# A change to a kernel

A Trainium2 kernel in raw Bass. Each change is traced through the code before it is run; then its result is given, and at the end why.

## The inputs

From the reference program:

~~~python
D_MODEL = 1024
BATCH = 1
SEQ = 512
DEPTH = 2
N_MIXERS = 2
N_MLA_LAYERS = (DEPTH + 1) // 2
N_DIL_LAYERS = DEPTH // 2
MLA_HEADS = 16
MLA_NOPE = 64
MLA_ROPE = 32
MLA_QK = MLA_NOPE + MLA_ROPE
MLA_V = 64
Q_LORA = 3 * D_MODEL // 8
KV_LORA = D_MODEL // 4
MLA_IN = Q_LORA + KV_LORA + MLA_ROPE
ROPE_THETA = 10000.0
Q_BLOCK = 128
DIL_GROUPS = ((128, 1), (512, 4), (2048, 16))
N_DIL_GROUPS = len(DIL_GROUPS)
DIL_HEADS = 16
DIL_HEAD_DIM = 64
DIL_IN = N_DIL_GROUPS * 3 * DIL_HEADS * DIL_HEAD_DIM
N_BUCKETS = 32
MAX_DISTANCE = 1024
D_FF = 4 * D_MODEL
N_MOD = 6
EPS = 1e-6
N_EVEN = (DEPTH + 1) // 2
N_ODD = DEPTH // 2
D_MIX = D_MODEL
A_DK = 128
A_DV = 128
A_WIDTH = D_MIX // 2
A_HEADS = A_WIDTH // A_DK
A_IN = 5 * A_WIDTH
HGRN_CHUNK = 32
B_DH = 64
B_WIDTH = D_MIX - A_WIDTH
B_HEADS = B_WIDTH // B_DH
DECAY_LORA = 64
AAA_LORA = 64
GATE_LORA = 128
B_SPLIT = (B_WIDTH, B_WIDTH, B_WIDTH, DECAY_LORA, DECAY_LORA, AAA_LORA, AAA_LORA, GATE_LORA)
B_IN = sum(B_SPLIT)
def setup_inputs(seed=0):
    out = dict(first_inputs(seed))
    for name, value in second_inputs(seed + 1).items():
        if name != "x":
            out[name + "_2"] = value
    return out
def setup_inputs(seed=0):
    import zlib
    import numpy as np
    out = dict(_drawn_inputs(seed))
    spreads = {}
    factors = {'norm_mix': 5.898,
     'mla_g_qa': 8.0,
     'mla_g_kva': 4.549,
     'mla_g_q': 8.0,
     'mla_g_k': 8.0,
     'dil_g_q': 8.0,
     'dil_g_k': 8.0,
     'final_g_2': 3.057}
    for name, (base, spread) in spreads.items():
        noise = np.random.default_rng([zlib.crc32(name.encode()), seed]).standard_normal(out[name].shape)
        drawn = base * np.exp(spread * noise) if base else spread * noise
        out[name] = jnp.asarray(drawn.astype(out[name].dtype))
    for name, factor in factors.items():
        out[name] = (out[name] * factor).astype(out[name].dtype)
    return out
~~~

## The kernel

This version passes the check below. Parts that the changes do not touch are left out, as marked.

~~~python
import math
from contextlib import ExitStack
from dataclasses import dataclass
import numpy as np
import concourse.bass as bass
from concourse import mybir
from concourse.alu_op_type import AluOpType as ALU
F32 = mybir.dt.float32
F32R = mybir.dt.float32r
I32 = mybir.dt.int32
BF16 = mybir.dt.bfloat16
ACT = mybir.ActivationFunctionType
# ... lines 13 to 15 left out
P = 128
SEQ, D = 512, 1024
KT = D // P
TT = SEQ // P
# ... lines 20 to 23 left out
Q_LORA, KV_LORA, MLA_IN = 384, 256, 672
QK, NOPE, ROPE_DIM, VD = 96, 64, 32, 64
# ... lines 26 to 102 left out
    def at(self, name, n):
        return n + self.base[name]
# ... lines 105 to 116 left out
class Kernel:
    def __init__(self, nc, ctx, ins, consts, out):
        self.nc, self.ctx, self.ins, self.consts, self.out = nc, ctx, ins, consts, out
        self.sg = Signals(nc, ctx)
        def sb(name, shape, dt=F32):
            return ctx.enter_context(nc.sbuf_tensor(name, shape, dt))
        self.xT = sb("xT", [P, KT, SEQ])
        end = nc.sbuf_usable_end // 64 * 64
        at_ring, at_hT, at_hi = end - 4 * RING, end - 4 * (RING + KT * SEQ), end - 4 * (RING + 2 * KT * SEQ)
        self.hT = nc.alloc_sbuf_tensor_at("hT", [P, KT, SEQ], F32, offset=at_hT)
# ... lines 127 to 143 left out
        self.gain = sb("gain", [P, KT])
        self.cond = sb("cond", [P, 2, KT])
        self.rs = sb("rs", [P, SEQ])
        self.eps = sb("eps", [P, 4])
        self.reset = sb("reset", [P, SEQ])
        self.tmp = sb("tmp", [P, 6, SEQ])
        self.ps = ctx.enter_context(nc.psum_tensor("ps", [P, 8, SEQ], F32))
# ... lines 151 to 162 left out
        at = self.pcol[name] + i
# ... lines 164 to 171 left out
    def start(self, block):
        nc, sg, ins = self.nc, self.sg, self.ins
        xin = self.hT[:].rearrange("p k s -> p (k s)").rearrange("p (t d) -> p t d", t=TT)
# ... lines 175 to 183 left out
        parts = [inside(f"table_{x}", 4736 + 96 * x, [3, 64]) for x in range(3)]
# ... lines 185 to 192 left out
        loads, at = [], 0
# ... lines 194 to 208 left out
        first = ("small", "ident", "ones")
        EARLY = 8
        PAIRS = 8
        MAIN = 2 * PAIRS
        tiles = [(g, p) for p in range(PAIRS) for g in (0, 1)] + [(2, p) for p in range(PAIRS)]
        keys = (160, P, 32)
        width = lambda g: 8 * keys[g]
# ... lines 216 to 222 stand in the diff
            [self.work(n, (2048,)) for n in (5376, 7424, 14080)]
        early_sums = self.tmp[:, 0, :]
        def step_points(out, g, n):
            k0 = self.block_start(n) if g == 0 else (n // 4 * P if g == 1 else n * 32)
            K = keys[g]
            return nc.vector.tensor_tensor(out.rearrange("p (m k) -> p m k", m=8),
                                           pos_k[:, g, k0:k0 + K].unsqueeze(1).to_broadcast([P, 8, K]),
                                           start_q[:, g, 8 * n:8 * n + 8].unsqueeze(2).to_broadcast([P, 8, K]), ALU.is_ge)
        def points(v, x):
            g, p = tiles[x]
            if x >= 3:
                v.wait_ge(sg["bias_full"], sg.at("bias_full", before(x - 2)))
            for e in range(2):
                last = step_points(G[x % 3][:, e, 0:width(g)], g, 2 * p + e)
            last.then_inc(sg["points"], 1)
        def products(pe, x):
            g, p = tiles[x]
            pe.wait_ge(sg["points"], sg.at("points", x + 1))
            for y, (lo, hi) in enumerate(CHUNKS[g]):
                c = before(x) + y
                if x >= MAIN + 2:
                    pe.wait_ge(sg["bias_copied"], sg.at("bias_copied", before(x - 1)))
                elif x < MAIN and c >= BANKS:
# ... lines 246 to 252 stand in the diff
            g, p = tiles[x]
            stage = bias_out[x % 3] if x < MAIN else narrow_out[p]
            if 3 <= x < MAIN:
# ... lines 256 to 262 stand in the diff
        @block.sync
        def _(sp):
            sp.dma_start(pos_i, ins["positions"][0:1, :].to_broadcast([P, SEQ])).then_inc(sg["pos_all"], 16)
            sp.dma_start(self.c["small"][:], self.consts["small"]).then_inc(sg["small_in"], 16)
            sp.wait_ge(sg["table_clear"], sg.at("table_clear", 1))
            tab = ins["rel_bias"]
            for at, row, lo, n in ((0, 0, 0, nb), (0, nb, nb + 1, nb - 1),
                                   (1, 0, 1, nb - 1), (1, nb, 0, 1), (1, nb + 1, nb + 1, nb - 2)):
                sp.dma_start(pieces[row:row + n, at, :], tab[lo:lo + n, :]).then_inc(sg["table_in"], 16)
# ... lines 272 to 289 left out
        def _(act):
# ... lines 291 to 293 left out
            def turned_in(k):
                act.wait_ge(sg["x_T"], sg.at("x_T", k + 1))
                nc.scalar.activation(self.xT[:, k, :], self.ps[:, 6 + k % 2, :], ACT.Copy).then_inc(sg["xT_ready"], 1)
# ... lines 297 to 300 left out
            for x in range(1, MAIN):
                out(act, x)
                if FIRST_T <= x < FIRST_SQ:
                    for k in range(2):
                        turned_in(2 * (x - FIRST_T) + k)
                if FIRST_SQ <= x < FIRST_SQ + KT:
                    k = x - FIRST_SQ
                    if k >= 2:
                        act.wait_ge(sg["x_summed"], sg.at("x_summed", k - 1))
                    nc.scalar.activation(self.tmp[:, k % 2, :], self.xT[:, k, :], ACT.Square).then_inc(sg["x_squared"], 1)
# ... lines 311 to 319 stand in the diff
        def _(v):
            nc.vector.memset(pieces[:], 0.0).then_inc(sg["table_clear"], 1)
            nc.vector.memset(rows[:, 5, :], 0.0).then_inc(sg["rows_clear"], 1)
            for i, e in enumerate((1e-6, 1e-5, 64e-5, 1e-12)):
                nc.vector.memset(self.eps[:, i:i + 1], e)
            nc.vector.memset(self.reset[:], 1.0)
            nc.vector.memset(table[:], 0.0)
            v.drain()
            nc.vector.memset(self.reset[:].rearrange("p (c t) -> p c t", t=CHUNK)[:, :, 0:1], 0.0)
# ... lines 329 to 332 left out
            def starts(g):
                for q in range(4):
                    o = slice(32 * q, 32 * q + 32)
# ... lines 336 to 340 left out
            points(v, 0)
# ... lines 342 to 344 left out
            for q in range(4):
                o = slice(32 * q, 32 * q + 32)
# ... lines 347 to 349 left out
            nc.vector.tensor_copy(parts[0][:], table[:])
            v.drain()
            nc.vector.tensor_tensor(left[:], table[:], parts[0][:], ALU.subtract)
            v.drain()
            nc.vector.tensor_copy(parts[1][:], left[:])
            v.drain()
            nc.vector.tensor_tensor(table[:], left[:], parts[1][:], ALU.subtract)
            v.drain()
            nc.vector.tensor_copy(parts[2][:], table[:]).then_inc(sg["padded"], 1)
# ... lines 359 to 366 left out
            points(v, 1)
            points(v, 2)
# ... lines 369 to 372 left out
            points(v, 3)
# ... lines 374 to 377 left out
            for x in range(4, MAIN):
                points(v, x)
# ... lines 380 to 385 left out
        def _(pe):
            def early_unit(n):
                pe.wait_ge(sg["cond"], sg.at("cond", 2))
                pe.wait_ge(sg[f"early_in{n}"], sg.at(f"early_in{n}", 16))
                for c in range(4):
                    last = nc.tensor.matmul(self.ps[32 * c:32 * c + 32, 6, :], self.cond[:, 0, n:n + 1].to_broadcast([P, 32]),
                                            slot[n][:, SEQ * c:SEQ * c + SEQ], start=n == 0, stop=n == EARLY - 1)
                last.then_inc(sg["early_used"], 1)
            pe.wait_ge(sg["padded"], sg.at("padded", 1))
# ... lines 395 to 398 left out
            for g in range(6):
                if g >= 2:
                    pe.wait_ge(sg["cols_ready"], sg.at("cols_ready", g - 1))
                nc.tensor.transpose(self.ps[:, 6 + g % 2, 0:P], rows[:, g, :], self.c["ident"][:])\
                    .then_inc(sg["rows_T"], 1)
            for x in range(2, MAIN):
                products(pe, x)
                if FIRST_T <= x < FIRST_SQ:
                    pe.wait_ge(sg["x_in"], sg.at("x_in", 16))
                    pe.wait_ge(sg["cols_ready"], sg.at("cols_ready", 6))
                    for k in range(2 * (x - FIRST_T), 2 * (x - FIRST_T) + 2):
                        if k >= 2:
                            pe.wait_ge(sg["xT_ready"], sg.at("xT_ready", k - 1))
                        for t in range(TT):
                            last = nc.tensor.transpose(self.ps[:, 6 + k % 2, t * P:(t + 1) * P],
                                                       xin[:, t, k * P:(k + 1) * P], self.c["ident"][:])
                        last.then_inc(sg["x_T"], 1)
                if FIRST_SQ <= x < FIRST_SQ + KT:
                    if x == FIRST_SQ:
                        pe.wait_ge(sg["xT_ready"], sg.at("xT_ready", KT))
                    early_unit(x - FIRST_SQ)
# ... lines 420 to 427 stand in the diff
                                           self.c["ident"][:])
            last.then_inc(sg["ada_sum"], 1)
            pe.sem_inc(sg["unit_done"], 2)
            pe.sem_inc(sg["w_split"], 2)
            pe.sem_inc(sg["out_free"], KT)
            pe.wait_ge(sg["const_in"], sg.at("const_in", 16 * (len(RESIDENT) - len(first))))
            pe.wait_ge(sg["bias_copied"], sg.at("bias_copied", before(MAIN)))
        def finished():
# ... lines 436 to 442 stand in the diff
        return wide(points), wide(products), wide(out), finished
    def _loop(self, eng, first, end, body):
        if end - first == 1:
            body(first)
        else:
            with eng.Fori(first, end) as i:
                body(i)
    def load_unit(self, sp, n, s, parts):
        sg = self.sg
        sp.wait_ge(sg["w_split"], sg.at("w_split", n + 1))
        for dst, src in parts:
# ... lines 454 to 468 left out
    def round_unit(self, eng, copy, n, in_slot, s, parts=1):
        sg = self.sg
        eng.wait_ge(sg[f"w_in{s}"], sg.at(f"w_in{s}", in_slot * (16 * parts)))
        eng.wait_ge(sg["unit_done"], sg.at("unit_done", n + 1))
        copy(self.w_hi[:, s, :], self.w_raw[:, s, :]).then_inc(sg["w_hi"], 1)
    def round_turn(self, eng, copy, i, units=range(UNITS), parts=1):
        for u in units:
            self.round_unit(eng, copy, i * UNITS + u, i * (UNITS // 2) + (u // 2 + 1), u % 2, parts)
    def act_copy(self, dst, src):
        return self.nc.scalar.activation(dst, src, ACT.Copy)
# ... lines 479 to 481 left out
        sg = self.sg
# ... lines 483 to 490 left out
    def hi_passes(self, out, s, lo, h, start):
        w_hi, w_lo, h_hi = self.w_hi[:, s, lo:lo + P], self.w_lo[:, s, lo:lo + P], self.h_hi[:, h, :]
        self.nc.tensor.matmul(out, w_hi, h_hi, start=start, stop=False)
        self.nc.tensor.matmul(out, w_lo, h_hi, start=False, stop=False)
    def lo_pass(self, out, s, lo, h, stop):
        return self.nc.tensor.matmul(out, self.w_hi[:, s, lo:lo + P], self.h_lo[:, h, :], start=False, stop=stop)
    def three_passes(self, out, s, lo, m, h, start, stop):
        self.hi_passes(out, s, lo, h, start)
        return self.lo_pass(out, s, lo, h, stop)
    def unit_by_pass(self, pe, u, out, freed):
        sg = self.sg
# ... lines 502 to 524 left out
        sg = self.sg
# ... lines 526 to 544 left out
    def stream_done(self, turns, parts=1, normed=False):
        n = UNITS * turns
        self.sg.passed(unit_done=n, w_in0=8 * n * parts, w_in1=8 * n * parts, w_hi=n, w_split=n,
                       out_full=(TURN - 1) * turns, out_free=TURN * turns)
# ... lines 549 to 572 left out
    def ada_sums(self, pe, bank, first=0, end=48, layer=0, signal=True):
        acc = self.ada_acc(layer)
        for m in range(first, end):
            last = self.nc.tensor.matmul(self.ps[:, bank, m:m + 1], acc[:, m * P:(m + 1) * P], self.c["ones"][:, 0:1],
                                         start=True, stop=True)
# ... lines 578 to 582 left out
            last = self.nc.tensor.matmul(self.ps[32 * c:32 * c + 32, bank, :], self.c["ones"][:, 0:32],
                                         acc[:, first * P + SEQ * c:first * P + SEQ * (c + 1)], start=True, stop=True)
# ... lines 585 to 587 left out
            last = self.nc.tensor.transpose(self.ps[:, bank, i * P:(i + 1) * P], copied[:, i * P:(i + 1) * P], self.c["ident"][:])
        return last
    def ada_bias_turned(self, layer, bank, first):
        bias = self.col("ada_b", layer * 48, 48) if layer < 2 else self.col("ada_b_2", (layer - 2) * 48, 48)
# ... lines 592 to 595 left out
    def ada_bias(self, layer, bank, first=0, end=48):
        bias = self.col("ada_b", layer * 48, 48) if layer < 2 else self.col("ada_b_2", (layer - 2) * 48, 48)
        return self.nc.vector.tensor_tensor(self.mod[:, layer, first:end], self.ps[:, bank, first:end], bias[:, first:end], ALU.add)
    ADA_UNITS = [(k, 2048 * g) for g in range(3) for k in range(KT)]
    def ada_unit_load(self, sp, layer, n):
        k, lo = self.ADA_UNITS[n]
# ... lines 602 to 610 left out
    def ada_unit_add(self, v, layer, n):
        acc, b = self.ada_acc(layer), 0 if layer < 2 else 1
        k, lo = self.ADA_UNITS[n]
# ... lines 614 to 624 left out
        self.sg.passed(ada_used=24, ada_in0=loads[0], ada_in1=loads[1])
    def first_units(self, parts=1):
        unit = [lambda act, n=n: self.round_unit(act, self.act_copy, n, n // 2 + 1, n % 2, parts) for n in range(3)]
        return unit[:1], unit[1:2], {4: unit[2]}
    def norm_after(self, block, g, layer, sub, bank, split, ada=None, ahead=None, ada_more=None, lo=None, early=0):
        nc, sg = self.nc, self.sg
# ... lines 631 to 634 left out
        gain = g if layer is None else self.gain
        ada_bank, rs_bank = (bank + 2) % KT, (bank + (1 if ada_more == "parts" else 5)) % KT
        ada_copy = self.tmp[:, 5, :]
        quarters = [slice(P * c, P * c + P) for c in range(4)]
        groups = [slice(32 * c, 32 * c + 32) for c in range(4)]
        by_bank = ada is None
        RS = 4 if by_bank else 1
        rs = self.ps[:, 4:8, 0:P] if by_bank else self.ps[:, rs_bank, :].rearrange("p (c t) -> p c t", c=4)
        by_quarter = lambda x: x.rearrange("p (c t) -> p c t", c=4)
        lo = self.h_lo if lo is None else lo
        @block.scalar
        def _(act):
            begun, between, among = ahead or ([], [], {})
            def squares(first, end):
                for k in range(first, end):
                    act.wait_ge(sg["out_free"], sg.at("out_free", KT + k + 1))
                    nc.scalar.activation(self.yT[:, k, :], self.xT[:, k, :], ACT.Square).then_inc(sg["squares"], 1)
# ... lines 652 to 659 left out
            nc.scalar.activation(self.rs[:, 0:P], self.rs[:, 0:P], ACT.Exp, scale=-0.5).then_inc(sg["rstd"], 1)
            for unit in between:
                unit(act)
            if layer is not None:
                for k in range(KT):
                    act.wait_ge(sg["normed"], sg.at("normed", k + 1))
                    nc.scalar.activation(self.h_hi[:, k, :] if split else dst[:, k, :], dst[:, k, :], ACT.Identity,
                                         bias=shift(k)).then_inc(sg["shifted"], 1)
# ... lines 668 to 671 left out
                nc.tensor.matmul(self.ps[:, to % KT, 0:P], self.c["ones"][:], self.c["ident"][:], start=True, stop=True)
# ... lines 673 to 677 left out
                    last = nc.tensor.matmul(self.ps[group, bank, 0:P], self.c["ones"][:, 0:32], self.yT[:, k, quarter],
                                            start=k == 0, stop=k == KT - 1)
# ... lines 680 to 742 left out
        sg.passed(squares=KT, sums=1, rstd=1, rs_full=RS, normed=KT, shifted=0 if layer is None else KT, out_free=KT)
# ... lines 744 to 746 left out
        sg = self.sg
# ... lines 748 to 750 left out
    def first_weights(self, act, r, units, parts):
        sg = self.sg
        act.wait_ge(sg[f"w_in{r}"], sg.at(f"w_in{r}", 16 * parts * (units // 2) + 16))
# ... lines 754 to 756 left out
        sg = self.sg
# ... lines 758 to 760 left out
    def project_back(self, block, W, rhs, n_in, layer, sub, first_bank=0, made=None, ada=None, tail=None, act_rows=0, dve_rows=0, ahead=KT):
        nc, sg = self.nc, self.sg
# ... lines 763 to 765 left out
        bank = lambda m: (m + first_bank) % KT
# ... lines 767 to 832 left out
        def _(v):
# ... lines 834 to 852 left out
            for m in range(KT):
# ... lines 854 to 857 left out
                nc.vector.scalar_tensor_tensor(
                    self.xT[:, m, :], self.ps[:, bank(m), :], self.mod[:, layer, m + 24 * sub + 16:m + 24 * sub + 17],
                    self.xT[:, m, :], ALU.mult, ALU.add).then_inc(sg["out_free"], 1)
        sg.passed(unit_done=n_in, w_in0=8 * n_in, w_in1=8 * n_in, w_hi=n_in, w_split=n_in, out_full=KT - 1,
                  h_hi=n_in, h_lo=n_in)
        if ada is not None:
            self.ada_units_done(ada.layer)
    def mlp(self, block, layer, ada):
        nc, sg = self.nc, self.sg
        tiles = D_FF // P
# ... lines 868 to 918 left out
        sg.passed(made=tiles)
    def final(self, block, g, first_bank):
        nc, sg = self.nc, self.sg
        bank = lambda m: (m + first_bank) % KT
# ... lines 923 to 928 left out
        rs, by_token = self.rs[:, 0:P], self.rs[:, P:P + TT]
# ... lines 930 to 934 left out
        def _(act):
            nc.scalar.preload_act_table_set(LN_EXP)
            for k in range(KT):
                freed(act, k)
                nc.scalar.activation(self.yT[:, k, :], self.xT[:, k, :], ACT.Square).then_inc(sg["squares"], 1)
# ... lines 940 to 942 left out
            nc.scalar.activation(rs, rs, ACT.Exp, scale=-0.5).then_inc(sg["rstd"], 1)
            act.wait_ge(sg["rs_full"], sg.at("rs_full", 1))
            nc.scalar.activation(by_token, turned, ACT.Copy).then_inc(sg["rs_in"], 1)
# ... lines 946 to 958 left out
        def _(pe):
            ident = self.c["ident"][:]
# ... lines 961 to 963 left out
                    last = nc.tensor.matmul(self.ps[32 * c:32 * c + 32, bank(0), 0:P], self.c["ones"][:, 0:32],
                                            self.yT[:, k, c * P:c * P + P], start=k == 0, stop=k == KT - 1)
# ... lines 966 to 985 left out
            nc.tensor.matmul(turned, rs, self.c["ident"][:, 0:P:32], start=True, stop=True).then_inc(sg["rs_full"], 1)
# ... lines 987 to 1015 left out
    def mla(self, block, g, layer, narrow):
        points, products, bias_out, begun = narrow
        nc, sg, ins = self.nc, self.sg, self.ins
        PAIRS, WQ, WK = HEADS // 2, 3 * 2 * P, 2 * P
        at = lambda n: self.at_big + 4 * n
# ... lines 1021 to 1059 left out
        blk, ident, ones = self.c["blk64"], self.c["ident"][:], self.c["ones"]
# ... lines 1061 to 1065 left out
        def _(sp):
# ... lines 1067 to 1086 left out
            sp.dma_start(pos_i, ins["positions"][0:1, :].to_broadcast([P, SEQ])).then_inc(sg["pos_in"], 16)
# ... lines 1088 to 1108 left out
        def _(pe):
            quarters = [slice(P * c, P * c + P) for c in range(TT)]
            groups = [slice(32 * c, 32 * c + 32) for c in range(TT)]
# ... lines 1112 to 1125 left out
            for k in range(KT):
                pe.wait_ge(sg["shifted"], sg.at("shifted", k + 1))
                for m in LATENTS:
                    lo, n = (m * P, P) if m < 5 else (MLA_IN - QK, QK)
# ... lines 1130 to 1307 left out
        def _(act):
            def round_heads(p):
# ... lines 1310 to 1315 left out
                nc.scalar.activation(w_hi[:, s, :], w_raw[:, s, :], ACT.Copy).then_inc(sg["head_hi"], 1)
            for k in range(KT):
                act.wait_ge(sg["normed"], sg.at("normed", k + 1))
                nc.scalar.activation(self.hT[:, k, :], self.hT[:, k, :], ACT.Identity, bias=shift(k)).then_inc(sg["shifted"], 1)
# ... lines 1320 to 1332 left out
            def latent_root(x):
# ... lines 1334 to 1337 left out
                nc.scalar.activation(lat_rs[x], lat_rs[x], ACT.Exp, scale=-0.5).then_inc(sg["lat_rstd"], 1)
            def latent_wide(x):
                act.wait_ge(sg["lat_spread"], sg.at("lat_spread", 2 - x))
                nc.scalar.activation(lat_wide[x], self.ps[:, 6 + x, :], ACT.Copy).then_inc(sg["lat_wide"], 1)
# ... lines 1342 to 1344 left out
            nc.scalar.activation(ks[0:QK], self.ps[0:QK, 5, :], ACT.Copy).then_inc(sg["rope_in"], 1)
# ... lines 1346 to 1353 left out
            for x, m in enumerate(ORDER):
                act.wait_ge(sg["lat_in"], sg.at("lat_in", x + 1))
                nc.scalar.activation(lat_hi[:, m, :], self.hT[:, m, :], ACT.Copy).then_inc(sg["lat_hi"], 1)
            def v_out(n):
                act.wait_ge(sg["v_full"], sg.at("v_full", n + 1))
                nc.scalar.activation(V[:, n // 2, (n % 2) * SEQ:(n % 2 + 1) * SEQ], self.ps[:, V_BANK[n % 4], :],
                                     ACT.Copy).then_inc(sg["v_out"], 1)
# ... lines 1361 to 1372 left out
            def key_roots(p):
# ... lines 1374 to 1379 left out
                nc.scalar.activation(rk, rk, ACT.Exp, scale=-0.5).then_inc(sg["rk"], 1)
# ... lines 1381 to 1386 left out
            def query_roots(p):
                act.wait_ge(sg["q_sums"], sg.at("q_sums", p + 1))
                x = rq[:, p % 2, :]
                nc.scalar.activation(x, self.ps[:, 1, 0:8], ACT.Ln, scale=1.0 / QK, bias=self.eps[:, 0:1])
                act.drain()
                nc.scalar.activation(x, x, ACT.Exp, scale=-0.5).then_inc(sg["rq"], 1)
            def exps(n):
                p, t = divmod(n, TT)
                for h in range(2):
# ... lines 1396 to 1399 left out
                    nc.scalar.activation(prob[:, 2 * (n % 2) + h, :], self.ps[:, 2 + 2 * (n % 2) + h, :], ACT.Exp,
                                         bias=neg_max[:, s, c], scale=rq[:, s, c], accum_out=total[:, s, c])\
                        .then_inc(sg["probs"], 1)
            def turn_out(n):
                act.wait_ge(sg["turned"], sg.at("turned", 2 * n + 1))
                nc.scalar.activation(probT[:, 0, :], self.ps[:, 6, :], ACT.Copy).then_inc(sg["turn_a"], 1)
            def spread_out(p):
# ... lines 1407 to 1409 left out
                nc.scalar.activation(spread, self.ps[:, 0, :], ACT.Copy).then_inc(sg["spread_in"], 1)
# ... lines 1411 to 1424 left out
            for n in range(STEPS + 1):
# ... lines 1426 to 1440 left out
                    round_heads(p + 2)
                elif p + 1 < PAIRS:
                    query_roots(p + 1)
                if p == PAIRS - 1 and t in (0, 2):
                    act.wait_ge(sg["late_parts"], sg.at("late_parts", t // 2 + 1))
                    nc.scalar.activation(late_copy, self.ps[:, 1, :], ACT.Copy).then_inc(sg["late_out"], 1)
        @block.vector
# ... lines 1448 to 1456 stand in the diff
            nc.vector.tensor_copy(t_pos, pos_i)
            v.drain()
            nc.vector.tensor_scalar(t_pos, t_pos, self.c["small"][:, 1:2], None, ALU.mult)
            v.drain()
            nc.vector.tensor_scalar(t_turn, t_pos, inv2pi, MAGIC, ALU.mult, ALU.add)
            v.drain()
            nc.vector.tensor_scalar(t_turn, t_turn, MAGIC, None, ALU.subtract)
# ... lines 1464 to 1482 left out
            for x in (1, 0):
                a, b = LAT[x]
                v.wait_ge(sg["lat_wide"], sg.at("lat_wide", 2 - x))
                for m in range(a, b):
                    gain = self.col("mla_g_qa", m) if x == 0 else self.col("mla_g_kva", m - 3)
                    nc.vector.scalar_tensor_tensor(self.hT[:, m, :], self.ps[:, m, :], gain, lat_wide[x],
                                                   ALU.mult, ALU.mult).then_inc(sg["lat_in"], 1)
            r = slice(NOPE, QK)
# ... lines 1491 to 1549 left out
            def outs(p):
                v.wait_ge(sg["o_full"], sg.at("o_full", p + 1))
                v.wait_ge(sg["spread_in"], sg.at("spread_in", p + 1))
                nc.vector.tensor_tensor(self.hT[:, p, :], self.ps[:, 7, :], spread, ALU.mult).then_inc(sg["made"], 1)
# ... lines 1554 to 1601 left out
        def _(pool):
# ... lines 1603 to 1610 left out
            def late(k):
                pool.wait_ge(sg["late_in0"], sg.at("late_in0", 16 * (k + 1)))
                cond = self.cond[:, 0, k:k + 1].to_broadcast([P, SEQ])
                parts = [slice(SEQ * x, SEQ * x + SEQ) for x in range(4)]
# ... lines 1615 to 1633 left out
        sg.passed(normed=KT, shifted=KT, ada_sum=2, scores=2 * STEPS,
                  probs=2 * STEPS)
        sg.over(lat_full=6, lat_sq=5, lat_sums=2, rope_in=1, krot=1, krot_in=1, lat_rstd=2, lat_spread=2, lat_wide=2, lat_in=5, lat_hi=5, lat_lo=5, v_full=8,
                v_out=8, mla_w_in=16 * KT, mla_w_v=32, mla_g=12 * 16, pos_in=16, angles=1, sin_cos=1, k_rope=1, turned_in=1,
                rope_sq=1, rope_sum=1, head_w0=16 * HEAD_LOADS * PAIRS // 2, head_w1=16 * HEAD_LOADS * PAIRS // 2,
                head_hi=PAIRS, head_split=PAIRS, qA_full=PAIRS, qB_full=PAIRS, k_full=PAIRS, qA_in=PAIRS, qA_sq=PAIRS, qB_in=PAIRS,
                qB_sq=PAIRS, q_sums=PAIRS, rq=PAIRS, k_sq=PAIRS, k_sum=PAIRS, k_sum_in=PAIRS, rk=PAIRS, kA=PAIRS,
                kB=PAIRS, maxes=2 * STEPS, turned=2 * STEPS, turn_a=STEPS, turn_v=STEPS, o_full=PAIRS, inv_total=PAIRS,
                spread=PAIRS, spread_in=PAIRS, late_in0=16 * KT, late_in1=16 * KT, late_used0=KT, late_used1=KT)
        sg.passed(late_in=2, late_parts=2, late_out=2)
# ... lines 1644 to 1650 left out
    def dilated(self, block):
        nc, sg, ins = self.nc, self.sg, self.ins
# ... lines 1653 to 1658 left out
        bias = self.work(15360, (4, SEQ))
# ... lines 1660 to 1692 left out
        quarter = lambda w, n: w[:, n % 4 // 2, n % 2 * SEQ:(n % 2 + 1) * SEQ]
        PAIRS, SLOTS = HEADS // 2, 4
# ... lines 1695 to 1725 left out
        place = {u: n for n, u in enumerate(units)}
# ... lines 1727 to 1800 left out
        def _(pool):
# ... lines 1802 to 1828 left out
            for n in range(first_unit[0] + 2):
                rest(n)
                if n == 3:
                    pool.wait_ge(sg["ada_sum"], sg.at("ada_sum", 0))
                    nc.gpsimd.memset(bias, 0.0).then_inc(sg["bias_blank"], 1)
# ... lines 1834 to 1851 left out
        def _(pe):
            ident, blk = self.c["ident"][:], self.c["blk64"][:]
# ... lines 1854 to 1901 left out
            def opening(x):
                n = [begin(kind, 0, 0, x) for kind in "kq"]
                for y in range(4):
                    k = 4 * x + y
                    hi, lo = ([quarter(w, m)[:, y * P:(y + 1) * P] for m in n] for w in (self.w_hi, self.w_lo))
# ... lines 1907 to 2068 left out
        def _(act):
            at = [4]
            def round_to(end):
                for n in range(at[0], min(end, len(units))):
# ... lines 2073 to 2076 left out
                    nc.scalar.activation(quarter(self.w_hi, n), quarter(self.w_raw, n), ACT.Copy).then_inc(sg["w_hi"], 1)
                at[0] = max(at[0], end)
            def rows_hi(g, ks):
                r = DIL[g][1]
                act.wait_ge(sg["unit_done"], sg.at("unit_done", place[("q", g - 1, 7, 1)] + 3))
                for k in ks:
                    nc.scalar.activation(self.h_hi[:, k, :].rearrange("p (r l) -> p r l", r=r),
                                         self.yT[:, k, :].rearrange("p (l r) -> p r l", r=r), ACT.Identity,
                                         bias=shift(k)).then_inc(sg["h_hi"], 1)
# ... lines 2086 to 2094 left out
            def root(kind, p):
# ... lines 2096 to 2103 left out
                nc.scalar.activation(x, x, ACT.Exp, scale=-0.5).then_inc(sg[f"root_{kind}"], 1)
            def exps(g, j, u, hh):
# ... lines 2106 to 2109 left out
                for x in range(per[g]):
                    own, c = stat[g % 2][:, j // 4, u * per[g] + x], half_heads(j) + hh
                    last = nc.scalar.activation(prob[:, hh, x * K:(x + 1) * K], s_sb[:, hh, x * K:(x + 1) * K], ACT.Exp,
                                                bias=own[:, c:c + 1], accum_out=own[:, 8 + c:9 + c])
                last.then_inc(sg["probs"], 1)
            def fades(g, j):
# ... lines 2116 to 2122 left out
                nc.scalar.activation(by_head(fade), to_width(lead), ACT.Exp).then_inc(sg["faded"], 1)
            def inverses(g, j):
# ... lines 2125 to 2129 left out
                nc.scalar.activation(by_head(inv_wide), to_width(inv), ACT.Copy).then_inc(sg["inv_wide"], 1)
            def rows_out(*ks):
                for k in ks:
                    act.wait_ge(sg["made"], sg.at("made", k + 1))
                    act.wait_ge(sg["unit_done"], sg.at("unit_done", place[("q", 2, 7, 1)] + 3))
                    nc.scalar.activation(self.h_hi[:, k, :], merged[:, k, :], ACT.Copy).then_inc(sg["h_hi"], 1)
# ... lines 2136 to 2197 left out
        def _(v):
# ... lines 2199 to 2205 left out
            def raw(kind, p):
                if p >= 24:
                    return
                v.wait_ge(sg["unit_done"], sg.at("unit_done", place[(kind,) + divmod(p, 8) + (1,)] + 3))
# ... lines 2210 to 2220 left out
            def centre(g, j, u, hh):
# ... lines 2222 to 2230 left out
                nc.vector.tensor_tensor(s_sb[:, hh, :], self.ps[:, 4 + hh, :], bias[:, b, :], ALU.add).then_inc(sg["added"], 1)
# ... lines 2232 to 2334 left out
            for p in range(24):
# ... lines 2336 to 2341 left out
                def clear():
                    if su(g, j, 0) in (22, 23):
                        b = 2 * (su(g, j, 0) % 2)
                        nc.vector.memset(bias[:, b:b + 2, :], NEG).then_inc(sg["bias_clear"], 1)
# ... lines 2346 to 2394 left out
            for m in range(KT):
                if m % 4 < 3:
                    v.wait_ge(sg["out_full"], sg.at("out_full", m // 4 * 3 + m % 4 + 1))
                else:
                    v.wait_ge(sg["unit_done"], sg.at("unit_done", place[("o", m // 4, KT - 1, 0)] + 3))
                nc.vector.scalar_tensor_tensor(self.xT[:, m, :], self.ps[:, OUT_BANK[m], :], self.mod[:, 1, m + 16:m + 17],
                                               self.xT[:, m, :], ALU.mult, ALU.add).then_inc(sg["out_free"], 1)
        n = len(units)
        sg.passed(unit_done=n, w_in0=16 * len(units[0::4]), w_in1=16 * len(units[1::4]), w_hi=n, w_split=n,
                  h_split=24, h_hi=16 + KT, h_lo=KT, ada_sum=3, out_full=6, made=KT)
        sg.over(raw_q=24, raw_k=24, sq_q=24, sq_k=24, ss_q=24, ss_k=24, root_q=24, root_k=24, ready_q=24, ready_k=24,
                scores=32, added=64, maxed=64, probs=64, probs_T=64, probsT_in=64, pv=32, v_out=12, v_ready=6, o_out=8,
                stats_T=4, ordered=4, handed=4, prev_in=4, spread=24, joined=16, joined_o=16, lead=16, faded=16, summed=16,
                inverted=8, inv_wide=8, dil_g=192, **{f"bias_stored{u}": 16 * count for u, count in enumerate(self.BIAS_STORES)},
                bias_blank=1, bias_masked=48, bias_clear=2,
                w_in2=16 * len(units[2::4]), w_in3=16 * len(units[3::4]),
# ... lines 2411 to 2414 left out
        nc, sg, ins = self.nc, self.sg, self.ins
# ... lines 2416 to 2502 left out
        self.stream_done(TURNS, parts=2, normed=True)
        sg.passed(convolved=FT2, gate_sig=FT2)
        self.project_back(block, ins["ffn_w_down_2"][l], lambda k: act_T[:, k, :], FT2, layer, 1, TURN * (TURNS % 2),
                          lambda n, j: sg.at("made", n + 1), ada, act_rows=2, dve_rows=2, ahead=6)
        sg.passed(made=FT2)
    def fourier_conv(self, block):
        nc, sg, ins = self.nc, self.sg, self.ins
# ... lines 2510 to 2589 left out
                last = nc.tensor.matmul(self.ps[:, 4, :], self.c["ones"][:], acc[:, c, :], start=(c == 0), stop=(c == CT - 1))
# ... lines 2591 to 2593 left out
                last = nc.tensor.matmul(self.ps[:, 5, :], self.c["ones"][:], sq[:, c, :], start=(c == 0), stop=(c == CT - 1))
# ... lines 2595 to 2601 left out
        def _(act):
# ... lines 2603 to 2618 left out
            for g in range(4):
                self.out_ready(act, 2, g)
                nc.scalar.activation(rows[:, g, 1, 1:SEQ // 2], self.ps[:, HOME[2] + g, SEQ - 1:SEQ // 2:-1], ACT.Copy)
                nc.scalar.activation(rows[:, g, 0, 0:SEQ // 2 + 1], self.ps[:, HOME[2] + g, 0:SEQ // 2 + 1], ACT.Copy).then_inc(sg["dft_rows"], 1)
            for g in range(4):
# ... lines 2624 to 2629 left out
                nc.scalar.activation(self.yT[:, g, :], self.ps[:, 6 + g % 2, :], ACT.Copy).then_inc(sg["four_out"], 1)
            for x in range(2):
                act.wait_ge(sg["ada_parts"], sg.at("ada_parts", x + 1))
                nc.scalar.activation(ada_copy[:, x, :], self.ps[:, 6 + x, :], ACT.Copy).then_inc(sg["ada_copied"], 1)
# ... lines 2634 to 2671 left out
        sg.passed(unit_done=n, w_in0=8 * n, w_in1=8 * n, w_hi=n, w_split=n, out_full=3 * (TURN - 1), h_split=KT, ada_sum=2)
        def act_tail(act, n):
            if n == 2:
# ... lines 2675 to 2678 left out
                nc.scalar.activation(rstd, rstd, ACT.Exp, scale=-0.5).then_inc(sg["cv_rstd"], 1)
# ... lines 2680 to 2699 left out
        sg.passed(made=CT)
        sg.passed(ada_parts=2, ada_copied=2)
        sg.over(ada_rest=1, dft_in=48, rows_end=1, gate_in=CT, dft_rows=4, spec_full=4, diag_in=CT * ON_PE, wide_in=CT, taps_full=CT, spec_in=4,
                four_full=4, four_out=4, conv_done=CT, cv_sums=1, cv_sq=CT, cv_var=1, cv_rstd=1, centred=CT, cv_normed=CT, ln_sig=CT)
    def round_quarter(self, act, n):
        sg = self.sg
        quarter = lambda w: w[:, n % 4 // 2, n % 2 * SEQ:(n % 2 + 1) * SEQ]
        act.wait_ge(sg[f"w_in{n % 4}"], sg.at(f"w_in{n % 4}", 16 * (n // 4 + 1)))
        act.wait_ge(sg["unit_done"], sg.at("unit_done", n - 4 + 1 + 2 if n >= 4 else n // 2 + 1))
        self.nc.scalar.activation(quarter(self.w_hi), quarter(self.w_raw), ACT.Copy).then_inc(sg["w_hi"], 1)
    def first_quarters(self):
        quarter = [lambda act, n=n: self.round_quarter(act, n) for n in range(4)]
        return quarter[:2], quarter[2:], {}
    def recurrent(self, block):
# ... lines 2714 to 2718 left out
        quarter = lambda w, n: w[:, n % 4 // 2, n % 2 * SEQ:(n % 2 + 1) * SEQ]
# ... lines 2720 to 2745 left out
        tiles = head_tiles(0) + [t for some in period_tiles for t in some]
# ... lines 2747 to 2782 left out
        def _(pe):
            at = [0]
            ident = self.c["ident"][:]
# ... lines 2786 to 2915 left out
        def _(act):
# ... lines 2917 to 2933 left out
            def log_forget(a, d):
                act.wait_ge(sg["f_in"], sg.at("f_in", 2 * a + d + 1))
                nc.scalar.activation(lf[:, d, :], f[:, d, :], ACT.Ln).then_inc(sg["lf_in"], 1)
            def root(b):
# ... lines 2938 to 2940 left out
                nc.scalar.activation(o_rs(b), o_rs(b), ACT.Exp, scale=-0.5).then_inc(sg["rstd"], 1)
            def exps(a, d):
# ... lines 2943 to 2951 left out
                nc.scalar.activation(dec(a, d), tot[d], ACT.Exp).then_inc(sg["exped"], 1)
            def turned(a, d):
# ... lines 2954 to 2956 left out
                nc.scalar.activation(keT[d], blocks(self.ps[:, 6 - 3 * d, :]), ACT.Copy).then_inc(sg["ket_in"], 1)
# ... lines 2958 to 2962 left out
            def rwkv_gates():
                act.wait_ge(sg["lora"], sg.at("lora", 1))
                nc.scalar.activation(turn0["SG"], self.ps[:, 3, :], ACT.Sigmoid, bias=self.col("rwkv_w0_2"))
                nc.scalar.activation(turn0["AA"], self.ps[:, 7, :], ACT.Sigmoid, bias=self.col("rwkv_a0_2")).then_inc(sg["lora_in"], 1)
# ... lines 2967 to 3230 left out
    def rwkv(self, block):
# ... lines 3232 to 3270 left out
        quarter = lambda w, n: w[:, n % 4 // 2, n % 2 * SEQ:(n % 2 + 1) * SEQ]
        units = [(m, None) for m in range(KT)] + [(0, 4), (0, 5), (0, 6), (1, 4), (1, 5), (1, 6), (0, 7), (1, 7)]
        w_first = ins["ab_w_out_2"][0].rearrange("(k p) (m c) -> m p k c", p=P, c=P)
        place = {u: n for n, u in enumerate(units)}
# ... lines 3275 to 3314 left out
        def _(pe):
            ident, blk = self.c["ident"][:], self.c["blk64"][:]
# ... lines 3317 to 3777 left out
        def _(v):
# ... lines 3779 to 3786 left out
            def before(m):
                if m % 2 == 0:
                    tt(EX, CUM, SG, ALU.subtract).then_inc(sg["summed"], 1)
                else:
                    v.drain()
                    stt(chunks(EX), chunks(CUM), -1.0, tb(1), ALU.mult, ALU.add)
# ... lines 3793 to 4024 left out
~~~

## The check

Each version is built for the chip and then run in the instruction-level simulator with its race detector on. The run must end, and the outputs must be finite and agree with the reference within bounds. A version can fail by a data race, a semaphore race, a deadlock, NaN or inf, wrong values, a read of memory that it has not written, or a refusal by the build. The simulator fills memory that was never written with NaN and refuses most reads of bytes that still belong to an earlier tile.

## Change 1, to the kernel above

~~~diff
--- before.py
+++ after.py
@@ -216,7 +216,12 @@
         CHUNKS = (((0, 480), (480, 960), (960, 1280)), ((0, 512), (512, 1024)), ((0, 256),))
         before = lambda x: sum(len(CHUNKS[g]) for g, _ in tiles[:x])
         BANKS = 6
-        bank = lambda x, y: (before(x) + y) % BANKS if x < MAIN else 6 + x % 2
+        place = lambda x, y: ((before(x) + y) % BANKS, 0) if x < MAIN else (6, x % 2 * 256)
+        quarters = [slice(P * c, P * c + P) for c in range(4)]
+        groups = [slice(32 * c, 32 * c + 32) for c in range(4)]
+        def product_out(x, y, n):
+            bank, at = place(x, y)
+            return self.ps[:, bank, at:at + n]
         FIRST_T = 2
         FIRST_SQ = FIRST_T + KT // 2
         slot = [self.ada_slot(0, n, 2048) for n in range(2)] + [self.ring[:, 2048 * n:2048 * n + 2048] for n in range(3)] + \
@@ -246,7 +251,7 @@
                     pe.wait_ge(sg["bias_copied"], sg.at("bias_copied", c - BANKS + 1))
                 for h in range(3):
                     for e in range(2):
-                        last = nc.tensor.matmul(self.ps[64 * e:64 * e + 64, bank(x, y), 0:hi - lo], parts[h][:, g, :],
+                        last = nc.tensor.matmul(product_out(x, y, hi - lo)[64 * e:64 * e + 64], parts[h][:, g, :],
                                                 G[x % 3][:, e, lo:hi], start=h == 0, stop=h == 2)
                 last.then_inc(sg["bias_full"], 1)
         def out(act, x):
@@ -256,7 +261,7 @@
                 act.wait_ge(sg[f"bias_stored{x % 3}"], sg.at(f"bias_stored{x % 3}", 16 * (x // 3)))
             for y, (lo, hi) in enumerate(CHUNKS[g]):
                 act.wait_ge(sg["bias_full"], sg.at("bias_full", before(x) + y + 1))
-                nc.scalar.activation(stage[:, lo:hi], self.ps[:, bank(x, y), 0:hi - lo], ACT.Copy).then_inc(sg["bias_copied"], 1)
+                nc.scalar.activation(stage[:, lo:hi], product_out(x, y, hi - lo), ACT.Copy).then_inc(sg["bias_copied"], 1)
             act.wait_ge(sg["bias_copied"], sg.at("bias_copied", before(x + 1)))
             act.dma_start(self.bias_dram[g].rearrange("(p e) h m k -> p (e h) (m k)", e=2)[p], stage[:, 0:width(g)])\
                 .then_inc(sg[f"bias_stored{x % 3 if x < MAIN else 3}"], 16)
@@ -311,9 +316,9 @@
                 if x == FIRST_SQ + KT:
                     nc.scalar.preload_act_table_set(LN_EXP)
                     act.wait_ge(sg["x_summed"], sg.at("x_summed", KT))
-                    nc.scalar.activation(self.rs[:], self.ps[:, 7, :], ACT.Ln, scale=1.0 / D, bias=self.eps[:, 0:1])
+                    nc.scalar.activation(self.rs[:, 0:P], self.ps[:, 7, 0:P], ACT.Ln, scale=1.0 / D, bias=self.eps[:, 0:1])
                     act.drain()
-                    nc.scalar.activation(self.rs[:], self.rs[:], ACT.Exp, scale=-0.5).then_inc(sg["x_rs"], 1)
+                    nc.scalar.activation(self.rs[:, 0:P], self.rs[:, 0:P], ACT.Exp, scale=-0.5).then_inc(sg["x_rs"], 1)
                     act.wait_ge(sg["early_used"], sg.at("early_used", EARLY))
                     nc.scalar.activation(early_sums, self.ps[:, 6, :], ACT.Copy).then_inc(sg["early_out"], 1)
         @block.vector
@@ -420,8 +425,15 @@
                 if FIRST_SQ + 1 <= x < FIRST_SQ + 1 + KT:
                     k = x - FIRST_SQ - 1
                     pe.wait_ge(sg["x_squared"], sg.at("x_squared", k + 1))
-                    nc.tensor.matmul(self.ps[:, 7, :], self.c["ones"][:], self.tmp[:, k % 2, :], start=k == 0, stop=k == KT - 1)\
-                        .then_inc(sg["x_summed"], 1)
+                    for group, quarter in zip(groups, quarters):
+                        last = nc.tensor.matmul(self.ps[group, 7, 0:P], self.c["ones"][:, 0:32], self.tmp[:, k % 2, quarter],
+                                                start=k == 0, stop=k == KT - 1)
+                    last.then_inc(sg["x_summed"], 1)
+            pe.wait_ge(sg["x_rs"], sg.at("x_rs", 1))
+            for group, quarter in zip(groups, quarters):
+                one = self.c["ident"][:, group.start:group.start + 1].to_broadcast([P, P])
+                last = nc.tensor.matmul(self.ps[:, 7, quarter], one, self.rs[:, 0:P], start=True, stop=True)
+            last.then_inc(sg["x_spread"], 1)
             pe.wait_ge(sg["early_out"], sg.at("early_out", 1))
             for i in range(4):
                 last = nc.tensor.transpose(self.ps[:, 6, i * P:(i + 1) * P], early_sums[:, i * P:(i + 1) * P],
@@ -436,7 +448,7 @@
             sg.over(cond=2, early_used=EARLY, early_out=1, **{f"early_in{n}": 16 for n in range(EARLY)},
                     rows_clear=1, x_in=16, const_in=16 * (len(RESIDENT) - len(first)), rows_in=16 * n_loads, cols_ready=6, sig_c=2,
                     rows_T=6, x_T=KT, xT_ready=KT, pos_all=16, small_in=16, table_clear=1, table_in=16 * 5, ident_in=32,
-                    points=len(tiles), padded=1, x_squared=KT, x_summed=KT, x_rs=1,
+                    points=len(tiles), padded=1, x_squared=KT, x_summed=KT, x_rs=1, x_spread=1,
                     bias_full=before(len(tiles)), bias_copied=before(len(tiles)))
         sg.passed(ada_sum=1)
         wide = lambda call: lambda eng, k: call(eng, MAIN + k)
@@ -1448,9 +1460,9 @@
         def _(v):
             nc.vector.scalar_tensor_tensor(self.gain[:], self.mod[:, layer, 8:16], 1.0, g, ALU.add, ALU.mult)
             v.drain()
-            v.wait_ge(sg["x_rs"], sg.at("x_rs", 1))
+            v.wait_ge(sg["x_spread"], sg.at("x_spread", 1))
             for k in range(KT):
-                nc.vector.scalar_tensor_tensor(self.hT[:, k, :], self.xT[:, k, :], self.gain[:, k:k + 1], self.rs[:],
+                nc.vector.scalar_tensor_tensor(self.hT[:, k, :], self.xT[:, k, :], self.gain[:, k:k + 1], self.ps[:, 7, :],
                                                ALU.mult, ALU.mult).then_inc(sg["normed"], 1)
                 points(v, k)
             v.wait_ge(sg["pos_in"], sg.at("pos_in", 16))
~~~

### Trace

Step 1. Hunks in order.
- Hunk 1: `bank(x, y)` becomes `place` and `product_out`. For x < MAIN = 16 the banks stay (count % 6). For x >= 16, bank 6 or 7 becomes bank 6 at column 0 or 256. `quarters` and `groups` are new.
- Hunks 2 and 3: the matmul output in `products` and the copy in `out` use `product_out`.
- Hunk 4: `Ln` and `Exp` work on `self.rs[:, 0:P]` from `ps[:, 7, 0:P]`.
- Hunk 5: one ones-matmul per k becomes four into partition groups of bank 7. After the loop, four matmuls spread `rs` over bank 7 and raise `x_spread`.
- Hunk 6: `x_spread=1` joins `sg.over`.
- Hunk 7: `mla`'s vector block waits on `x_spread` and reads `ps[:, 7, :]` in place of `self.rs[:]`.

Step 2. Is the new sum right? For k = 0, group 0, the output is `ps[0:32, 7, 0:128]`, with lhsT `ones[:, 0:32]` and rhs `tmp[:, 0, 0:128]`; group 3 gives partitions 96:128 from tokens 384:512. Each group is its own quadrant. Could `start=k == 0` of one group clear another's bits? The Trainium skill's PSUM page gives the zero region as the bank times the quadrants written, so the four groups are independent. k = 1..7 accumulate and k = 7 stops. Row 32c+i, column t holds the sum for token 128c + t.

Step 3. Is `tmp` safe? The increment sits on the last of four matmuls, and matmuls complete in program order, so `act.wait_ge(sg["x_summed"], sg.at("x_summed", k - 1))` still covers all four reads before slot k % 2 is rewritten. FIRST_SQ = 2 + 4 = 6, so PE runs k at x = 7..14, eight increments. ACT at x = 14 waits for 8 before `Ln`. This closes.

Step 4. The spread. `one` is `ident[:, 32c]` broadcast to [P, P], so one[p, i] is 1 only at p = 32c. The output at column 128c + t is rs[32c, t], which is token 128c + t on every partition. c = 0 takes partition 0 and c = 3 takes partition 96; both were written by `Exp` over all 128 partitions. The four `start=True` matmuls share bank 7, and each clears bits but not data; none accumulates, so earlier quarters survive. A zero-step stationary operand already appears in `early_unit`. Values and shapes hold.

Step 5. Bank 7 ordering in `start`. PE overwrites columns 0:128, which `Ln` reads. `pe.wait_ge(sg["x_rs"], ...)` is met by `Exp`, issued after `act.drain()`, so `Ln` has finished. Can this wait deadlock? ACT reaches `x_rs` inside x = 14, needing `x_summed` 8, which PE raises at x = 14. PE's remaining `products(15)` uses counts 38 and 39 and waits for `bias_copied` 33 and 34; before(14) = 35, so ACT has met those by `out(13)`. There is no cycle. `early_out` comes from ACT independently of the spread.

Step 6. The vector read. `scalar_tensor_tensor` takes `xT` from SBUF, the gain as a per-partition scalar and `ps[:, 7, :]` as its only PSUM tensor; this is legal. `x_spread` rides on the last spread matmul, so the bytes are there. Could a narrow product overwrite bank 7 during these eight reads? `place` now returns bank 6 for every x >= 16, which closes that. Lines 1112 to 1125 of PE are left out, so their banks cannot be checked.

Step 7. The name `x_spread`: how `Signals` makes semaphores is in omitted lines. The printed uses are one increment, one wait and one `sg.over` entry, which agree.

Step 8. Bank 6 at the start of `mla`. x = 16 used bank 6 before as well. Its product waits for `points` 17, raised after the gain, which reads `mod`, on the vector queue. That placement is unchanged. x = 17 is new there, as are all later odd x.

Step 9. Narrow tiles by hand. before(16) = 8·3 + 8·2 = 40 and each narrow tile is one chunk.
- x = 16: bank 6, columns 0:256, chunk 40.
- x = 17: bank 6, columns 256:512, chunk 41. `x >= MAIN + 2` is false and `x < MAIN` is false, so there is no `bias_copied` wait at all.
- x = 18: columns 0:256, waits for before(17) = 41, meaning the copy of 16 is done; the copy of 17 may still be running.
- x = 23: waits for before(22) = 46, the copy of 21 done; the copy of 22 is not covered.

So `products` for x may write bank 6 while `out` for x - 1 reads bank 6. The columns are disjoint, so the bytes do not clash, and the `start` of x clears only bits of a finished group. Is the bank itself safe? The old placement put x and x - 1 in banks 6 and 7, which made a two-tile lag safe. The PSUM page warns that TensorE writing and ScalarE reading one bank and quadrant at once is a collision even at disjoint columns. The products write partitions 0:64 and 64:128, and the copy reads all 128, so every quadrant is shared.

Step 10. Does another wait order the two? `points` for x >= 3 waits for `bias_full` of x - 3, which concerns PE, not ACT. In `mla`, PE waits for `shifted` k + 1 before its latents, and ACT raises `shifted` after `normed`. If ACT's copy of k - 1 stood before `shifted` of k, and PE's product k after that wait, the pair would be ordered. The calls of `products` and `bias_out` in `mla` lie in lines left out (from 1130 and from 1320), so that order is not shown. Among printed lines only the `bias_copied` wait guards the bank, and it lags one tile too far.

Step 11. Remaining places. `lat_wide` reads banks 6 and 7 later, downstream of all `normed` and `shifted`; the writers are omitted. Leaving `rs[:, P:]` unwritten matters only to a reader of those columns; `norm_after` uses `0:P`, and `final` names `P:P + TT` as a target it writes.

Step 12. Weighing. The sum, spread, waits and operand rules hold. The one fault found is the shared bank 6: product x against copy x - 1, unordered by the printed guard from x = 17 on. It is a PSUM bank conflict rather than wrong numbers. The omitted interleaving through `shifted` could order the pair, which leaves real room for a pass. The forecast is a data race by bank conflict.

Verdict before the run: it fails with a data race (chance of passing: 41 in 100).

### Result

The version failed with a data race.

~~~text
PsumBankConflict: PSUM bank conflict (core 0): Activation READ(ps) and the earlier PE WRITE(ps) both use PSUM bank 6, partitions 0-31, and nothing orders them: the earlier instruction is PE instruction #373 and engine Activation is only synchronized with PE instructions through #362.
Prior Instruction I-1050 :  PE Matmult out=[dt.float32@ps_set+3328:[[4096, 64], [1, 256]]] in=[dt.bfloat16@points_2_65_set:[[2560, 128], [1, 256]], dt.bfloat16@table_2_62_set+128:[[192, 128], [1, 64]]] start_tensor_calc=False stop_tensor_calc=True tile_size=(128, 64) tile_position=(0, 0) 
Current Instruction I-2570 : ACT Activation wait:S[bias_full]>=41 out=[dt.float32@big_set+22016:[[22528, 128], [1, 256]]] in=[dt.float32@ps_set+3072:[[4096, 128], [1, 256]], 0, 1, 0] func=ActivationFunctionType.Copy  update:S[bias_copied]++1
~~~

## Why change 1 failed

Another version passed the same check. Against the failing version (the hunks that bear on the fault; one other is left out):

~~~diff
--- before.py
+++ after.py
@@ -216,12 +216,9 @@
         CHUNKS = (((0, 480), (480, 960), (960, 1280)), ((0, 512), (512, 1024)), ((0, 256),))
         before = lambda x: sum(len(CHUNKS[g]) for g, _ in tiles[:x])
         BANKS = 6
-        place = lambda x, y: ((before(x) + y) % BANKS, 0) if x < MAIN else (6, x % 2 * 256)
+        bank = lambda x, y: (before(x) + y) % BANKS if x < MAIN else 6 + x % 2
         quarters = [slice(P * c, P * c + P) for c in range(4)]
         groups = [slice(32 * c, 32 * c + 32) for c in range(4)]
-        def product_out(x, y, n):
-            bank, at = place(x, y)
-            return self.ps[:, bank, at:at + n]
         FIRST_T = 2
         FIRST_SQ = FIRST_T + KT // 2
         slot = [self.ada_slot(0, n, 2048) for n in range(2)] + [self.ring[:, 2048 * n:2048 * n + 2048] for n in range(3)] + \
@@ -251,7 +248,7 @@
                     pe.wait_ge(sg["bias_copied"], sg.at("bias_copied", c - BANKS + 1))
                 for h in range(3):
                     for e in range(2):
-                        last = nc.tensor.matmul(product_out(x, y, hi - lo)[64 * e:64 * e + 64], parts[h][:, g, :],
+                        last = nc.tensor.matmul(self.ps[64 * e:64 * e + 64, bank(x, y), 0:hi - lo], parts[h][:, g, :],
                                                 G[x % 3][:, e, lo:hi], start=h == 0, stop=h == 2)
                 last.then_inc(sg["bias_full"], 1)
         def out(act, x):
@@ -261,7 +258,7 @@
                 act.wait_ge(sg[f"bias_stored{x % 3}"], sg.at(f"bias_stored{x % 3}", 16 * (x // 3)))
             for y, (lo, hi) in enumerate(CHUNKS[g]):
                 act.wait_ge(sg["bias_full"], sg.at("bias_full", before(x) + y + 1))
-                nc.scalar.activation(stage[:, lo:hi], product_out(x, y, hi - lo), ACT.Copy).then_inc(sg["bias_copied"], 1)
+                nc.scalar.activation(stage[:, lo:hi], self.ps[:, bank(x, y), 0:hi - lo], ACT.Copy).then_inc(sg["bias_copied"], 1)
             act.wait_ge(sg["bias_copied"], sg.at("bias_copied", before(x + 1)))
             act.dma_start(self.bias_dram[g].rearrange("(p e) h m k -> p (e h) (m k)", e=2)[p], stage[:, 0:width(g)])\
                 .then_inc(sg[f"bias_stored{x % 3 if x < MAIN else 3}"], 16)
@@ -321,6 +318,8 @@
                     nc.scalar.activation(self.rs[:, 0:P], self.rs[:, 0:P], ACT.Exp, scale=-0.5).then_inc(sg["x_rs"], 1)
                     act.wait_ge(sg["early_used"], sg.at("early_used", EARLY))
                     nc.scalar.activation(early_sums, self.ps[:, 6, :], ACT.Copy).then_inc(sg["early_out"], 1)
+            act.wait_ge(sg["x_spread"], sg.at("x_spread", 1))
+            nc.scalar.activation(self.rs[:], self.ps[:, 7, :], ACT.Copy).then_inc(sg["x_wide"], 1)
         @block.vector
         def _(v):
             nc.vector.memset(pieces[:], 0.0).then_inc(sg["table_clear"], 1)
@@ -1460,9 +1459,9 @@
         def _(v):
             nc.vector.scalar_tensor_tensor(self.gain[:], self.mod[:, layer, 8:16], 1.0, g, ALU.add, ALU.mult)
             v.drain()
-            v.wait_ge(sg["x_spread"], sg.at("x_spread", 1))
+            v.wait_ge(sg["x_wide"], sg.at("x_wide", 1))
             for k in range(KT):
-                nc.vector.scalar_tensor_tensor(self.hT[:, k, :], self.xT[:, k, :], self.gain[:, k:k + 1], self.ps[:, 7, :],
+                nc.vector.scalar_tensor_tensor(self.hT[:, k, :], self.xT[:, k, :], self.gain[:, k:k + 1], self.rs[:],
                                                ALU.mult, ALU.mult).then_inc(sg["normed"], 1)
                 points(v, k)
             v.wait_ge(sg["pos_in"], sg.at("pos_in", 16))
~~~

The change puts every narrow tile in PSUM bank 6: `(6, x % 2 * 256)`. Product 17 can therefore write columns 256:512 while copy 16 reads columns 0:256.

The message shows this pair: the PE output at `ps_set+3328` is 6·512 + 256, and the Activation input at `ps_set+3072` is 6·512, waiting for `bias_full` 41 = before(16) + 1.

The guard is `if x >= MAIN + 2: pe.wait_ge(sg["bias_copied"], sg.at("bias_copied", before(x - 1)))`. It does not fire for x = 17, and later covers only copy x − 2. That lag was safe with `6 + x % 2`, where x and x − 1 used different banks.

The repair restores that `bank` line and both of its uses, which cures the conflict. Bank 7 then takes odd tiles again, so the scale must leave it: the `ACT.Copy` into `self.rs[:]` raises `x_wide`, and the vector engine waits for it and reads `self.rs[:]`. Product 17 needs `points` 18, which follows that wait.

The deciding rule comes from the message and the skill's PSUM page: TensorE writing and ScalarE reading one bank and quadrant collide even at disjoint columns. By that page a chip would raise `PSUM_COLLISION`, and the read could return wrong data, whenever the two overlap in time.

The trace in hindsight. Step 9 decided it: no `bias_copied` wait for x = 17, and one that reaches only copy x − 2 from x = 18. Its numbers recount: before(16) = 40, before(17) = 41, before(22) = 46.

Steps 6, 7 and 10 rested partly on left-out lines. The result settles the doubt of step 10: nothing orders product 17 before or after copy 16, so the `shifted` waits do not help. The left-out PE banks of step 6 and the `Signals` question of step 7 are not settled by this message alone, though the passing version still raises `x_spread` and waits for it, now on Activation instead of the vector engine.

To carry over. When a change packs two alternating PSUM outputs into one bank at different columns, check that the wait before each TensorE write covers the previous tile's read by another engine, since a two-tile lag was safe only with two banks.
